# A change to a kernel

A Trainium2 kernel in Tile. Each change is traced through the code before it is run; then its result is given, and at the end why.

## The inputs

From the reference program:

~~~python
D_MODEL = 1024
BATCH = 1
SEQ = 256
DEPTH = 2
ATTN_HEADS = 16
HEAD_DIM = 64
ATTN_WIDTH = ATTN_HEADS * HEAD_DIM
IDX_HEADS = 8
IDX_DIM = 64
IDX_SCALE = (IDX_HEADS ** -0.5) * (IDX_DIM ** -0.5)
TOPK_MAX = 256
Q_BLOCK = 128
ROPE_THETA = 10000.0
D_INNER = 2 * D_MODEL
SSM_HEAD_DIM = 64
SSM_HEADS = D_INNER // SSM_HEAD_DIM
SSM_GROUPS = 4
HEADS_PER_GROUP = SSM_HEADS // SSM_GROUPS
D_STATE = 128
SSM_CONV = 4
SSM_CHUNK = 256
XBC_WIDTH = D_INNER + 2 * SSM_GROUPS * D_STATE
D_FF = 2816
FFN_CONV = 3
EPS = 1e-6
SPLITS = (ATTN_WIDTH, ATTN_WIDTH, ATTN_WIDTH, IDX_HEADS * IDX_DIM, IDX_DIM, IDX_HEADS,
          D_INNER, XBC_WIDTH, SSM_HEADS, D_MODEL, D_MODEL)
IN_WIDTH = sum(SPLITS)
SPLIT_POINTS = tuple(int(v) for v in np.cumsum(SPLITS)[:-1])
DEPTH_2 = 1
N_HEADS = D_MODEL // HEAD_DIM
N_MOBA = N_HEADS // 4
N_FOX = (N_HEADS - N_MOBA) // 2
N_DIL = N_HEADS - N_MOBA - N_FOX
N_ALIBI = N_MOBA + N_DIL
MOBA_BLOCK = 256
MOBA_TOPK = 3
MOBA_QCHUNK = 32
def setup_inputs(seed=0):
    out = dict(first_inputs(seed))
    for name, value in second_inputs(seed + 1).items():
        if name != "x":
            out[name + "_2"] = value
    return out
def setup_inputs(seed=0):
    import zlib
    import numpy as np
    out = dict(_drawn_inputs(seed))
    spreads = {}
    factors = {'q_norm_g': 7.449,
     'k_norm_g': 7.283,
     'ssm_conv_b': 8.0,
     'd_skip': 3.242,
     'ffn_conv_b': 8.0,
     'attn_norm_2': 2.978,
     'q_gain_2': 6.313,
     'k_gain_2': 6.254,
     'out_gain_2': 4.468,
     'mlp_norm_2': 3.542}
    for name, (base, spread) in spreads.items():
        noise = np.random.default_rng([zlib.crc32(name.encode()), seed]).standard_normal(out[name].shape)
        drawn = base * np.exp(spread * noise) if base else spread * noise
        out[name] = __import__('jax').numpy.asarray(drawn.astype(out[name].dtype))
    for name, factor in factors.items():
        out[name] = (out[name] * factor).astype(out[name].dtype)
    return out
~~~

## The kernel

This version passes the check below. Parts that the changes do not touch are left out, as marked.

~~~python
from contextlib import ExitStack
import numpy as np
import concourse.bass as bass
import concourse.tile as tile
from concourse import mybir
from concourse._compat import with_exitstack
F32 = mybir.dt.float32
F32R = mybir.dt.float32r
I32 = mybir.dt.int32
AF = mybir.ActivationFunctionType
OP = mybir.AluOpType
AX = mybir.AxisListType
P = 128
T = 256
TS = T + 2
D = 1024
KD = 8
# ... lines 18 to 26 left out
WB = 4
# ... lines 28 to 32 left out
N_FOX = 6
# ... lines 34 to 42 left out
def block_stack(ctx: ExitStack, tc: tile.TileContext, A, out, dbg=None):
    nc = tc.nc
    pool = ctx.enter_context(tc.tile_pool(name="sb", bufs=1))
    psum = ctx.enter_context(tc.tile_pool(name="ps", bufs=1, space=bass.MemoryType.PSUM))
    def sb(shape, tag, dtype=F32, bufs=1):
# ... lines 48 to 53 stand in the diff
    def show(name, ap):
        if dbg is not None and name in dbg:
            nc.gpsimd.dma_start(dbg[name], ap)
    def bc(ap, shape):
        return ap.broadcast_to(list(shape))
    kc = sb([P, 704], "kc")
    nc.sync.dma_start(kc, A["consts"])
    ident = kc[:, 0:128]
    tri_ones = kc[:, 128:384]
# ... lines 63 to 68 left out
    rows = sb([P, 390], "rows")
# ... lines 70 to 72 left out
    def constants():
        nc.sync.dma_start(rows, A["rows"].partition_broadcast(P))
        nc.sync.dma_start(par[1], A["par1"])
        nc.sync.dma_start(par2, A["par2"])
        V.tensor_copy(identr, ident)
        V.tensor_copy(onehotr, onehot)
        for o, lo in ((0, 0), (P, P), (T, 0)):
            V.tensor_scalar(maskr[:, o:o + P], tri_ones[:, lo:lo + P], -1.0, -NEG, op0=OP.add, op1=OP.mult)
# ... lines 81 to 86 left out
    def log1p_exp(u, shape, tag):
        a = sb(shape, tag + "a")
        z = sb(shape, tag + "z")
        q = sb(shape, tag + "q")
        V.scalar_tensor_tensor(a, u, -1.0, u, op0=OP.mult, op1=OP.max)
        S.activation(a, a, AF.Exp, scale=-1.0)
        V.tensor_scalar(z, a, 2.0, None, op0=OP.add)
        V.reciprocal(z, z)
        V.tensor_tensor(z, a, z, op=OP.mult)
        V.tensor_tensor(a, z, z, op=OP.mult)
        V.tensor_scalar(q, a, 1.0 / 15, None, op0=OP.mult)
        for k in (13, 11, 9, 7, 5, 3):
            V.scalar_tensor_tensor(q, q, 1.0 / k, a, op0=OP.add, op1=OP.mult)
        V.scalar_tensor_tensor(q, q, 1.0, z, op0=OP.add, op1=OP.mult)
        return q
# ... lines 102 to 121 left out
        V.tensor_scalar(half, ang, 0.5, None, op0=OP.mult)
        V.tensor_tensor(x2, half, half, op=OP.mult)
# ... lines 124 to 131 left out
        V.scalar_tensor_tensor(ps_, ps_, 1.0, half, op0=OP.add, op1=OP.mult)
# ... lines 133 to 137 left out
        V.scalar_tensor_tensor(sin, pc_, 1.0, ps_, op0=OP.add, op1=OP.mult)
        V.tensor_scalar(sin, sin, 2.0, None, op0=OP.mult)
        V.tensor_tensor(cos, ps_, ps_, op=OP.mult)
# ... lines 141 to 144 left out
    def rope_tables(g, scale, tag):
        cos, sin = trig["cos"], trig["sin"]
        ct = sb([P, 2, 64], tag + "c")
        st = sb([P, 2, 64], tag + "s")
        for t in range(2):
            if g is None:
                V.tensor_copy(ct[:, t, 0:32], cos[:, t])
                V.tensor_copy(ct[:, t, 32:64], cos[:, t])
                V.tensor_scalar(st[:, t, 0:32], sin[:, t], -1.0, None, op0=OP.mult)
                V.tensor_copy(st[:, t, 32:64], sin[:, t])
            else:
                V.scalar_tensor_tensor(ct[:, t, 0:32], cos[:, t], scale, g[:, 0:32], op0=OP.mult, op1=OP.mult)
                V.scalar_tensor_tensor(ct[:, t, 32:64], cos[:, t], scale, g[:, 32:64], op0=OP.mult, op1=OP.mult)
                V.scalar_tensor_tensor(st[:, t, 0:32], sin[:, t], -scale, g[:, 32:64], op0=OP.mult, op1=OP.mult)
                V.scalar_tensor_tensor(st[:, t, 32:64], sin[:, t], scale, g[:, 0:32], op0=OP.mult, op1=OP.mult)
        return ct, st
# ... lines 161 to 163 left out
    S.activation(ctmp, cact, AF.Tanh, scale=0.5)
    V.scalar_tensor_tensor(cact, ctmp, 1.0, cact, op0=OP.add, op1=OP.mult)
    class Stream:
        def __init__(self, ap):
            self.ap, self.at = ap, 0
        def load(self, n):
            raw = sb([P, 2048], "raw", bufs=RAW)
            nc.sync.dma_start(raw[:, 0:n], self.ap[:, self.at:self.at + n])
            self.at += n
            return raw
    def split(raw, n):
        wh = sb([P, 1024], "wh", F32R, WB)
        wl = sb([P, 1024], "wl", F32R, WB)
        S.copy(wh[:, 0:n], raw)
        V.tensor_tensor(wl[:, 0:n], raw, wh[:, 0:n].bitcast(F32), op=OP.subtract)
        return wh, wl
    def split_act(src, hi, lo):
        S.copy(hi, src)
        V.tensor_tensor(lo, src, hi.bitcast(F32), op=OP.subtract)
    def cm(ws, n_tiles, kt_n, xh, xl, evac):
        total, at = n_tiles * kt_n, 0
        acc = None
        while at < total:
            nb = min(16, total - at)
            raw = ws.load(nb * 128)
            for h0 in range(0, nb, 8):
                hb = min(8, nb - h0)
                wh, wl = split(raw[:, h0 * 128:(h0 + hb) * 128], hb * 128)
# ... lines 192 to 198 stand in the diff
                    TE.matmul(acc, wl[:, w], xh(k), start=False, stop=k == kt_n - 1)
                    if k == kt_n - 1:
                        evac(n, acc)
                    at += 1
                yield
    def tm(ws, width, xh, xl, evac):
        raw = ws.load(8 * width)
        acc = ps_mm()[:, 0:2 * width].rearrange("p (t n) -> p t n", t=2)
        for hf in range(2):
            wh, wl = split(raw[:, hf * 4 * width:(hf + 1) * 4 * width], 4 * width)
            for t in range(2):
                tk = slice(t * P, t * P + P)
                for j in range(4):
                    k = hf * 4 + j
                    w = slice(j * width, (j + 1) * width)
                    TE.matmul(acc[:, t], xh(k)[:, tk], wh[:, w], start=k == 0 and t == 0, stop=False)
                    TE.matmul(acc[:, t], xl(k)[:, tk], wh[:, w], start=False, stop=False)
                    TE.matmul(acc[:, t], xh(k)[:, tk], wl[:, w], start=False, stop=k == 7 and t == 1)
            if hf == 1:
                evac(acc)
            yield
    def first(ws, items, xh, xl, evacs):
# ... lines 221 to 227 stand in the diff
                m = min(part, per - k1)
                wh, wl = split(raw[:, k1 * total:(k1 + m) * total], m * total)
                for j in range(m):
                    k = k0 + k1 + j
                    o = j * total
                    for a, it in zip(acc, items):
                        w = slice(o, o + it[1])
                        o += it[1]
                        if it[0] == "c":
                            c = slice(0, it[2])
                            TE.matmul(a[0:it[1], c], wh[:, w], xh(k)[:, c], start=k == 0, stop=False)
                            TE.matmul(a[0:it[1], c], wh[:, w], xl(k)[:, c], start=False, stop=False)
                            TE.matmul(a[0:it[1], c], wl[:, w], xh(k)[:, c], start=False, stop=k == KD - 1)
                            continue
                        for t in range(2):
                            tk = slice(t * P, t * P + P)
                            b = a[:, t * it[1]:(t + 1) * it[1]]
                            TE.matmul(b, xh(k)[:, tk], wh[:, w], start=k == 0 and t == 0, stop=False)
                            TE.matmul(b, xl(k)[:, tk], wh[:, w], start=False, stop=False)
                            TE.matmul(b, xh(k)[:, tk], wl[:, w], start=False, stop=k == KD - 1 and t == 1)
                yield
        for a, it, ev in zip(acc, items, evacs):
            ev(a[0:it[1]] if it[0] == "c" else a[:, 0:2 * it[1]].rearrange("p (t n) -> p t n", t=2))
    def weave(dense, side):
        dense = list(dense)
        n = sum(d[1] for d in dense)
        done = at = 0
        for g, _ in dense:
            for _ in g:
                done += 1
                while at < len(side) and at * n < done * len(side):
                    side[at]()
                    at += 1
                background()
# ... lines 262 to 275 stand in the diff
            ada_work.pop(0)()
    mods = [sb([P, 48], f"mod{l}") for l in range(2)]
    gains = [sb([P, 16], f"gain{l}") for l in range(2)]
    def pcol(l, name):
        a, b = PC[name]
        return par[l][:, a:b]
    def ada_steps(l, tags=None):
        ws = Stream(A[f"ada{l}"])
        mod, gain = mods[l], gains[l]
        def step(i):
            def f():
                raw = sb([P, 2, 1024], tags[i], bufs=1) if tags else sb([P, 2, 1024], "raw", bufs=RAW)
                nc.sync.dma_start(raw.rearrange("p a b -> p (a b)"), ws.ap[:, i * 2048:(i + 1) * 2048])
                for j in range(2):
                    n = i + 8 * j if i < 8 else 2 * i + j
                    V.scalar_tensor_tensor(raw[:, j], raw[:, j], 0.5, cact, op0=OP.mult, op1=OP.mult,
                                           accum_out=mod[:, n:n + 1])
                if i < 8:
                    m, b_ = [x.rearrange("p (a b) -> p a b", b=8)[:, :, i] for x in (mod[:, 0:16], par[l][:, 0:16])]
                    V.tensor_tensor(m, m, b_, op=OP.add)
                    V.scalar_tensor_tensor(gain[:, i:i + 1], mod[:, 8 + i:9 + i], 1.0, pcol(l, "norm1_g")[:, i:i + 1],
                                           op0=OP.add, op1=OP.mult)
                    return
                s = slice(2 * i, 2 * i + 2)
                V.tensor_tensor(mod[:, s], mod[:, s], par[l][:, s], op=OP.add)
                if 16 <= i < 20:
                    c = 2 * i - 32
                    V.scalar_tensor_tensor(gain[:, 8 + c:10 + c], mod[:, s], 1.0, pcol(l, "norm2_g")[:, c:c + 2],
                                           op0=OP.add, op1=OP.mult)
            return f
        return [step(i) for i in range(24)]
    class Norm:
        def __init__(self, n, inv_n, keep=False):
            self.n, self.inv_n, self.seen, self.keep = n, inv_n, 0, keep
        def add(self, x):
            self.seen += 1
            sq = sb([P, T], "nacc" if self.seen == 1 else "t1k", bufs=2 if self.seen == 1 else 9)
# ... lines 313 to 319 left out
            ss = ps_sd()
# ... lines 321 to 328 left out
            pb = ps_sd()
            for t in range(2):
                TE.matmul(pb[:, t * P:(t + 1) * P], bc(y[:, t:t + 1], [P, P]), ident, start=True, stop=True)
            self.rows = pb[:, 0:T]
            if self.keep:
                self.rows = sb([P, T], "nrows")
                S.copy(self.rows, pb[:, 0:T])
    xT = sb([P, KD, T], "X")
    nc.scalar.dma_start(xT, A["xT"])
    class Normed:
        def __init__(self):
            self.h = sb([P, KD, T], "H0", F32R)
            self.l = sb([P, KD, T], "H1", F32R)
        def add(self, k, rows, gain, shift):
            a = sb([P, T], "t1k", bufs=9)
            V.scalar_tensor_tensor(a, xT[:, k], gain[:, k:k + 1], rows, op0=OP.mult, op1=OP.mult)
# ... lines 345 to 350 left out
        def all(self, rows, gain, shift):
            for k in range(KD):
                self.add(k, rows, gain, shift)
        def parts(self):
            return (lambda k: self.h[:, k]), (lambda k: self.l[:, k])
    class Scaled(Normed):
        def __init__(self, tags):
            self.h = sb([P, KD, TS], tags[0], F32R)
            self.l = sb([P, KD, TS], tags[1], F32R)
        def add(self, k, gain, shift):
# ... lines 361 to 364 left out
            if shift is not None:
                c = bc(shift[:, k:k + 1], [P, 2])
                V.tensor_copy(h[:, T:TS], c)
                V.tensor_tensor(l[:, T:TS], c, h[:, T:TS].bitcast(F32), op=OP.subtract)
    def behind(rows, shifted, ev, n):
        def f(acc):
            u = sb([P, T], "t1k", bufs=9)
            V.tensor_tensor(u, acc[:, 0:T], rows, op=OP.mult)
            if shifted:
                b = sb([P, 1], "sft", bufs=4)
                V.tensor_copy(b, acc[:, T:T + 1])
                S.activation(u, u, AF.Identity, bias=b)
# ... lines 377 to 391 stand in the diff
        t1 = res.rearrange("p t (h d) -> p t h d", d=HD)
        t2 = sb([P, 2, 256], "rp2", bufs=2)[:, :, 0:w].rearrange("p t (h d) -> p t h d", d=HD)
        def tab(x, lo, hi):
            return bc(x[:, :, lo:hi].unsqueeze(2), [P, 2, nh, hi - lo])
        V.tensor_tensor(t1, a4, tab(ct, 0, 64), op=OP.mult)
        V.tensor_tensor(t2[:, :, :, 0:32], a4[:, :, :, 32:64], tab(st, 0, 32), op=OP.mult)
        V.tensor_tensor(t2[:, :, :, 32:64], a4[:, :, :, 0:32], tab(st, 32, 64), op=OP.mult)
        G.tensor_tensor(t1, t1, t2, op=OP.add)
    def head_rstd(acc, nh, tok=None):
# ... lines 401 to 411 left out
        if tok is not None:
            V.tensor_tensor(y.rearrange("p (t h) -> p t h", t=2), y.rearrange("p (t h) -> p t h", t=2),
                            bc(tok.unsqueeze(2), [P, 2, nh]), op=OP.mult)
        return y
    def by_head(dst, src, r, nh):
        V.tensor_tensor(dst.rearrange("p t (h d) -> p t h d", d=HD),
                        src.rearrange("p t (h d) -> p t h d", d=HD),
                        bc(r.rearrange("p (t h) -> p t h", t=2).unsqueeze(3), [P, 2, nh, HD]), op=OP.mult)
    def softmax_steps(p, qt, kt, v, logits, o_evac):
        st = {}
        def scores():
# ... lines 423 to 425 left out
            for j in range(2):
                sc = ps_sd()
                hp = slice(j * HD, (j + 1) * HD)
                TE.matmul(sc[:, 0:P], qt[hp, 0:P], kt[hp, 0:P], start=True, stop=True)
                TE.matmul(sc[:, P:384], qt[hp, P:T], kt[hp, 0:T], start=True, stop=True)
                for t in range(2):
                    o, w = SPAN[t]
                    c = slice(2 * t + j, 2 * t + j + 1)
                    logits(p, t, j, sc[:, o:o + w], pr[:, j, o:o + w], nm[:, c], sm[:, c])
            rs = sb([P, 4], "rsm", bufs=3)
            V.reciprocal(rs, sm)
            for t in range(2):
                o, w = SPAN[t]
# ... lines 439 to 445 stand in the diff
            pb = ps_sd()
            for j in range(2):
                TE.transpose(pa[:, j * P:(j + 1) * P], pr[:, j, 0:P], ident)
            for i in range(2):
                for j in range(2):
                    TE.transpose(pb[:, (i * 2 + j) * P:(i * 2 + j + 1) * P],
# ... lines 452 to 457 stand in the diff
                rows_ = slice(j * HD, (j + 1) * HD)
                hc = slice(h * HD, (h + 1) * HD)
                TE.matmul(po[rows_, 0:P], v[:, 0, hc], pts[:, 0, j], start=True, stop=True)
# ... lines 461 to 467 stand in the diff
    def hi_tiles(n, tags):
        return [sb([P, T], f"Q{i}", F32R) for i in range(16)] + lo_tiles(n - 16, tags)
    def first_layer(l, norm, scaled):
        ws = Stream(A[f"w{l}"])
        mod, gain = mods[l], gains[l]
        rw = rows[:, l * 192:(l + 1) * 192]
        g1h = sb([P, 8], "g1h")
        nd = Normed()
        hh, hl = nd.parts()
        oa = None
        def ev_ga(n, acc):
            nonlocal oa
            if oa is None:
                oa = sb([P, KD, T], "O")
            S.activation(oa[:, n], acc, AF.Tanh, scale=0.5)
        if scaled is None:
            steps = ada_steps(0, ["S0", "S1", "M", "O", "B2", "B3", "S0", "S1"])
            g = first(ws, [("c", P, T)] * 4, hh, hl, [lambda acc, n=n: ev_ga(n, acc[:, 0:T]) for n in range(4)])
            for k in range(KD):
                steps[k]()
                nd.add(k, norm.rows, gain[:, 0:8], mod[:, 0:8])
                if k % 2 == 1:
                    next(g)
            run(g)
            constants()
            rotary()
        else:
            g = first(ws, [("c", P, TS)] * 4, *scaled.parts(),
                      [behind(norm.rows, True, ev_ga, n) for n in range(4)])
            for _ in range(4):
# ... lines 498 to 503 stand in the diff
        V.tensor_scalar(cbh, pcol(l, "conv_b"), 0.5, None, op0=OP.mult)
        qc, qs_ = rope_tables(rw[:, 64:128], -0.125, "rq")
        kc_, ks_ = rope_tables(rw[:, 128:192], 1.0, "rk")
        ic, is_ = rope_tables(None, 1.0, "ri")
        qk = [sb([P, T], f"Q{i}") for i in range(16)]
# ... lines 509 to 516 left out
            def f(acc):
                r = sb([P, 2, 256], "rp1", bufs=2)
                rope(acc, 4, ic, is_, r)
                transpose_heads(r, lambda p: iqt[:, 2 * i + p], 2)
            return f
        def ev_misc(acc):
# ... lines 523 to 527 left out
            V.tensor_tensor(dtu, acc[:, :, 72:104], bc(rw[:, 0:32].unsqueeze(1), [P, 2, 32]), op=OP.add)
        qr = [None] * 4
        def ev_q(i):
            def f(acc):
                qr[i] = head_rstd(acc, 4)
                x = sb([P, 2, 256], "rp1", bufs=2)
                rope(acc, 4, qc, qs_, x)
                transpose_heads(x, lambda p: qk[2 * i + p], 2)
            return f
        def ev_k(i):
            def f(acc):
                r = head_rstd(acc, 4)
                x = sb([P, 2, 256], "rp1", bufs=2)
                rope(acc, 4, kc_, ks_, x)
                by_head(x, x, r, 4)
                transpose_heads(x, lambda p: qk[8 + 2 * i + p], 2)
            return f
        def ev_v(i):
            def f(acc):
                S.copy(v[:, :, i * 256:(i + 1) * 256], acc)
            return f
        for i in range(2):
            run(tm(ws, 256, hh, hl, ev_iq(i)))
        run(tm(ws, 104, hh, hl, ev_misc))
        def group(i):
            for ev in (ev_q(i), ev_k(i), ev_v(i)):
                yield from tm(ws, 256, hh, hl, ev)
        run(group(0))
        work = [b3[:, 1920:2048], b3[:, 1664:1920]]
        def index_scores(h):
            def f():
                r = slice(h % 2 * HD, (h % 2 + 1) * HD)
                sc = ps_sd()
                TE.matmul(sc[:, 0:P], iqt[r, h // 2, 0:P], ikt[r, 0:P], start=True, stop=True)
                TE.matmul(sc[:, P:384], iqt[r, h // 2, P:T], ikt[r, 0:T], start=True, stop=True)
                rl = sb([P, 384], "rp2", bufs=2)
                S.activation(rl, sc[:, 0:384], AF.Relu)
                for t in range(2):
                    o, w = SPAN[t]
                    prev = cneg[:, T - w:T] if h == 0 else work[t]
                    V.scalar_tensor_tensor(work[t], rl[:, o:o + w], iw[:, t, h:h + 1], prev,
                                           op0=OP.mult, op1=OP.add)
            return f
        def keep(t):
            def f():
                o, w = SPAN[t]
                for _ in range(N_KEEP // 8):
                    m8 = sb([P, 8], "m8", bufs=2)
                    V.max(m8, work[t])
                    V.match_replace(work[t], m8, work[t], TAKEN)
                V.tensor_scalar(work[t], work[t], -2e38, -NEG, op0=OP.is_gt, op1=OP.mult)
                V.tensor_tensor(amask[:, o:o + w], work[t], cneg[:, T - w:T], op=OP.subtract)
# ... lines 580 to 583 left out
        def o_evac(p, po):
# ... lines 585 to 587 left out
        def logits(p, t, j, sc, dst, nm, sm):
            o, w = SPAN[t]
            h4 = 2 * p % 4 + j
            V.tensor_tensor_reduce(dst, sc, amask[:, o:o + w], qr[p // 2][:, 4 * t + h4:4 * t + h4 + 1], 3e38,
                                   op0=OP.add, op1=OP.min, accum_out=nm)
            S.activation(dst, dst, AF.Exp, scale=-1.0, bias=nm, accum_out=sm)
# ... lines 594 to 596 left out
        bcm = sb([P, KD, T], "M")
        def ev_xbc(n, acc):
            ch = n + 16 if n < 8 else n - 8
            dst = bcm[:, n] if n < 8 else xs[ch // 8][:, ch % 8]
            c = sb([P, T], "t1k", bufs=9)
# ... lines 602 to 605 left out
            th = sb([P, T], "t1k", bufs=9)
# ... lines 607 to 609 left out
            th = sb([P, T], "t1k", bufs=9)
# ... lines 611 to 614 left out
        weave([(group(i), 6) for i in range(1, 4)] + [(cm(ws, 24, 8, hh, hl, ev_xbc), 24)], side)
# ... lines 616 to 618 left out
        yh = []
        yl = []
        core = {}
        def steps_dt():
# ... lines 623 to 632 left out
            pc = ps_sd()
            TE.matmul(pc[0:64, 0:T], a2[:, 0].rearrange("p a b -> p (a b)"), tri_ones, start=True, stop=False)
            TE.matmul(pc[0:64, P:T], a2[:, 1].rearrange("p a b -> p (a b)"), tri_ones[:, 0:P], start=False, stop=True)
            csf = sb([64, T], "csf")
# ... lines 637 to 641 left out
            pn = ps_sd()
            for t in range(2):
                TE.transpose(pn[:, t * 32:(t + 1) * 32], csf[0:32, t * P:(t + 1) * P], ident[0:32, 0:32])
            ncs = sb([P, 2, 32], "ncs")
# ... lines 646 to 648 left out
            def f():
                pcb = ps_sd()
                TE.matmul(pcb[:, 0:T], bcm[:, g, 0:P], bcm[:, 4 + g], start=True, stop=True)
                TE.matmul(pcb[:, T:384], bcm[:, g, P:T], bcm[:, 4 + g, P:T], start=True, stop=True)
                cb = sb([P, 384], "rp1", bufs=2)
                S.copy(cb, pcb[:, 0:384])
                xd = sb([P, 2, 512], "PT", bufs=2)
                for t in range(2):
                    px = ps_sd()
                    for j in range(4):
                        c = 4 * g + j
                        TE.transpose(px[:, j * P:(j + 1) * P], xs[c // 8][:, c % 8, t * P:(t + 1) * P], ident)
                    V.tensor_tensor(xd[:, t].rearrange("p (h d) -> p h d", d=HD),
                                    px.rearrange("p (h d) -> p h d", d=HD),
                                    bc(core["dt"][:, t, 8 * g:8 * g + 8].unsqueeze(2), [P, 8, HD]), op=OP.mult)
                core.update(cb=cb, xd=xd)
            return f
        def pair(c):
            def f():
                py = ps_sd()
                for j in range(2):
                    h = 2 * c + j
                    pd = ps_sd()
                    TE.matmul(pd[:, 0:384], bc(onehotr[:, h:h + 1], [64, P]), core["cs2"], start=True, stop=False)
                    TE.matmul(pd[:, 0:384], identr, maskr, start=False, stop=True)
                    e = sb([P, 384], "rp2", bufs=2)
                    S.activation(e[:, 0:T], pd[:, 0:T], AF.Exp, bias=core["ncs"][:, 0, h:h + 1])
                    S.activation(e[:, T:384], pd[:, T:384], AF.Exp, bias=core["ncs"][:, 1, h:h + 1])
                    w = e
                    V.tensor_tensor(w, e, core["cb"], op=OP.mult)
                    r = slice(j * HD, (j + 1) * HD)
                    hc = slice((h % 8) * HD, (h % 8 + 1) * HD)
                    TE.matmul(py[r, 0:T], core["xd"][:, 0, hc], w[:, 0:T], start=True, stop=False)
                    TE.matmul(py[r, P:T], core["xd"][:, 1, hc], w[:, T:384], start=False, stop=True)
                x = xs[c // 8][:, c % 8]
                V.scalar_tensor_tensor(x, x, pcol(l, "d_skip")[:, c:c + 1], py[:, 0:T], op0=OP.mult, op1=OP.add)
            return f
        def group_end(g):
            def f():
                tiles = [xs[c // 8][:, c % 8] for c in range(4 * g, 4 * g + 4)]
                nm = Norm(4, 0.25 / 512)
                for x in tiles:
                    nm.add(x)
                pb = nm.rows
                if g % 2 == 0:
                    yl.append(sb([P, KD, T], ("B2", "B3")[g // 2], F32R))
                for c in range(4 * g, 4 * g + 4):
                    x = xs[c // 8][:, c % 8]
                    V.scalar_tensor_tensor(x, x, gs[:, c:c + 1], pb, op0=OP.mult, op1=OP.mult)
                    yh.append(sb([P, T], f"Q{c}", F32R))
                    split_act(x, yh[c], yl[c // 8][:, c % 8])
# ... lines 700 to 710 left out
        for g in range(2):
            side += [group_start(g)] + [pair(c) for c in range(4 * g, 4 * g + 4)]
# ... lines 713 to 716 left out
        weave([(cm(ws, 4, 8, hh, hl, lambda n, acc: ev_ga(4 + n, acc)), 4),
               (cm(ws, 8, 8, lambda k: ath[k], lambda k: atl[k], ev_oa), 8)], side)
        side = []
        for g in range(2, 4):
            side += [group_start(g)] + [pair(c) for c in range(4 * g, 4 * g + 4)]
        zgen = cm(ws, 16, 8, hh, hl, ev_z)
        for c in range(16):
            if c % 2 == 0 or c % 8 == 1:
                side.pop(0)()
# ... lines 726 to 729 left out
        for _ in zgen:
            pass
        if l == 0:
            show("oa", oa[:, 0]), show("y0", xs[0][:, 0]), show("dt", core["dt"]), show("ncs", core["ncs"])
        mh = sb([P, KD, T], "S0", F32R)
        ml = sb([P, KD, T], "S1", F32R)
        def ev_os(i):
            def f(n, acc):
                k = 2 * i + n
                b = sb([P, T], "t1k", bufs=9)
                V.scalar_tensor_tensor(b, tg[n], 1.0, acc, op0=OP.add, op1=OP.mult)
                G.tensor_tensor(oa[:, k], oa[:, k], b, op=OP.add)
                split_act(oa[:, k], mh[:, k], ml[:, k])
            return f
        for i in range(4):
            run(cm(ws, 2, 8, hh, hl, ev_gate))
            run(cm(ws, 2, 16, lambda k: yh[k], lambda k: yl[k // 8][:, k % 8], ev_os(i)))
        V.tensor_scalar(g1h, mod[:, 16:24], 0.5, None, op0=OP.mult)
        norm = Norm(KD, 1.0 / D, True)
        sc = Scaled(("M", "O"))
        def ev_out(n, acc):
# ... lines 751 to 757 stand in the diff
        hh, hl = nd.parts()
        fwh = sb([P, 22, 3], "fwh")
        fbh = sb([P, 22], "fbh")
        fw = pcol(l, "ffn_w").rearrange("p (a b) -> p a b", b=3)
        V.tensor_scalar(fwh, fw[:, 22:44], 0.5, None, op0=OP.mult)
# ... lines 763 to 765 left out
        def ev_up(n, acc):
            i, gate = divmod(n, 2)
            w3 = fwh[:, i] if gate else fw[:, i]
            b_ = fbh[:, i:i + 1] if gate else pcol(l, "ffn_b")[:, i:i + 1]
            c = sb([P, T], "t1k", bufs=9)
# ... lines 771 to 774 left out
            if not gate:
                val[0] = c
                return
            th = sb([P, T], "t1k", bufs=9)
# ... lines 779 to 783 left out
        g = first(ws, [("c", P, TS)] * 4, *sc.parts(), [behind(norm.rows, True, ev_up, n) for n in range(4)])
        for _ in range(4):
            next(g)
        nd.all(norm.rows, gain[:, 8:16], mod[:, 24:32])
        ph = hi_tiles(22, ("M",))
        pl = lo_tiles(22, ("B2", "B3", "S0"))
        run(g)
        run(cm(ws, 40, 8, hh, hl, lambda n, acc: ev_up(n + 4, acc)))
        norm2 = Norm(KD, 1.0 / D, True)
        sc = Scaled(("S1", "O"))
        def ev_down(n, acc):
            V.scalar_tensor_tensor(xT[:, n], acc, mod[:, 40 + n:41 + n], xT[:, n], op0=OP.mult, op1=OP.add)
            norm2.add(xT[:, n])
            if l == 0:
                sc.add(n, gains[1][:, 0:8], mods[1][:, 0:8])
            else:
                sc.add(n, par2[:, 0:8], None)
        pace(2)
        run(cm(ws, 8, 22, lambda k: ph[k], lambda k: pl[k], ev_down))
        show(f"x{l}", xT)
        return norm2, sc
    def second_layer(norm, sc):
# ... lines 806 to 808 left out
        ws = Stream(A["w2"])
        nd = Normed()
        hh, hl = nd.parts()
        qk = [sb([P, T], f"Q{i}") for i in range(16)]
# ... lines 813 to 816 left out
        fx = sb([P, 2, 6], "fx")
        def ev_qk(i, which, tok=None):
            def f(acc):
                r = head_rstd(acc, 4, tok)
                x = sb([P, 2, 256], "rp1", bufs=2)
                V.tensor_tensor(x, acc, bc(gains[:, which, i * 256:(i + 1) * 256].unsqueeze(1), [P, 2, 256]),
                                op=OP.mult)
                by_head(x, x, r, 4)
                transpose_heads(x, lambda p: qk[8 * which + 2 * i + p], 2)
            return f
        def ev_v(i, tok=None):
            def f(acc):
                dst = v[:, :, i * 256:(i + 1) * 256]
                if tok is None:
                    S.copy(dst, acc)
                    return
                for t in range(2):
                    S.activation(dst[:, t], acc[:, t], AF.Copy, scale=tok[:, t:t + 1])
            return f
        g = first(ws, [("t", 256)] * 3, *sc.parts(), [ev_qk(0, 0, norm.tok), ev_qk(0, 1, norm.tok), ev_v(0, norm.tok)])
        for _ in range(8):
            next(g)
        nd.all(norm.rows, par2[:, 0:8], None)
        run(g)
# ... lines 841 to 885 stand in the diff
        def logits(p):
            def f(p, t, j, sc, dst, nm, sm):
                h = 2 * p + j
                w = SPAN[t][1]
# ... lines 890 to 896 stand in the diff
                    return
                dil = h >= N_MOBA + N_FOX
                slope = SLOPES[h - N_MOBA - N_FOX] if dil else SLOPES[N_DIL + h]
                tab = dist_dil if dil else dist
                V.scalar_tensor_tensor(dst, tab[:, lo:T], slope, sc, op0=OP.mult, op1=OP.add)
                V.tensor_reduce(nm, dst, AX.X, OP.max, negate=True)
                if not dil:
                    S.activation(dst, dst, AF.Exp, bias=nm, accum_out=sm)
                else:
                    S.activation(dst, dst, AF.Exp, bias=nm)
                    V.scalar_tensor_tensor(dst, dst, 1.0, mult_dil[:, lo:T], op0=OP.mult, op1=OP.mult,
                                           accum_out=sm)
            return f
        og = sb([P, KD], "og")
        V.tensor_copy(og, par2[:, 8:16])
        V.tensor_scalar(og[:, 2:5], par2[:, 10:13], 0.5, None, op0=OP.mult)
        yh = [None] * KD
        yl = [None] * KD
        def group_norm(a, b):
            def f():
                nm = Norm(b - a, 1.0 / (128 * (b - a)))
                for k in range(a, b):
                    nm.add(y[:, k])
                for k in range(a, b):
                    V.scalar_tensor_tensor(y[:, k], y[:, k], og[:, k:k + 1], nm.rows, op0=OP.mult, op1=OP.mult)
                    if a == 2:
                        V.scalar_tensor_tensor(y[:, k], gf[:, k - 2], 1.0, y[:, k], op0=OP.add, op1=OP.mult)
                    yh[k] = sb([P, T], f"Q{k}", F32R)
# ... lines 925 to 938 stand in the diff
        def ev_out(n, acc):
# ... lines 940 to 946 stand in the diff
        ph = pl = None
        def ev_up(n, acc):
            r = sb([P, T], "t1k", bufs=9)
            S.activation(r, acc, AF.Relu)
            G.tensor_tensor(r, r, r, op=OP.mult)
            split_act(r, ph[n], pl[n])
        g = first(ws, [("c", P, T)] * 4, *sc.parts(), [behind(norm.rows, False, ev_up, n) for n in range(4)])
        for _ in range(4):
            next(g)
        nd.all(norm.rows, par2[:, 16:24], None)
        ph = hi_tiles(32, ("S0", "S1"))
        pl = lo_tiles(32, ("B2", "B3", "M", "O"))
        run(g)
        run(cm(ws, 28, 8, hh, hl, lambda n, acc: ev_up(n + 4, acc)))
# ... lines 961 to 963 left out
        run(cm(ws, 8, 32, lambda k: ph[k], lambda k: pl[k], ev_down))
    norm, scaled = Norm(KD, 1.0 / D, True), None
    for k in range(KD):
# ... lines 967 to 971 left out
def _cm(w, tiles=None):
    k, n = w.shape
    b = w.reshape(k // P, P, n // P, P).transpose(1, 2, 0, 3)
    if tiles is not None:
        b = b[:, tiles]
    return b.reshape(P, -1)
def _first(ws):
    return _tm(np.concatenate(ws, axis=1))
def _tm(w):
    return w.reshape(KD, P, -1).transpose(1, 0, 2).reshape(P, -1)
def _cols(v):
    return v.reshape(-1, P).T
def _pack_first(i, l):
    w = i["w_in"][l]
    ga, gm = w[:, 8808:9832], w[:, 9832:10856]
    parts = [_first([ga[:, 128 * n:128 * n + 128] for n in range(4)]), _tm(w[:, 3072:3328]), _tm(w[:, 3328:3584]),
             _tm(np.concatenate([w[:, 3584:3656], w[:, 8776:8808]], axis=1))]
    parts += [_tm(w[:, c + 256 * j:c + 256 * j + 256]) for j in range(4) for c in (0, 1024, 2048)]
    parts += [_cm(w[:, 5704:8776], list(range(16, 24)) + list(range(16)))]
    parts += [_cm(ga, [4, 5, 6, 7]), _cm(i["w_attn_o"][l])]
    parts.append(_cm(w[:, 3656:5704]))
# ... lines 993 to 1007 stand in the diff
    k = np.arange(P)
    q = np.arange(P)[:, None]
    z = np.zeros((P, 704), np.float32)
    z[:, 0:128] = np.eye(P)
# ... lines 1012 to 1025 left out
def _layout(i):
    i = {k: np.asarray(v) for k, v in i.items()}
    a = {}
    a["consts"], a["tables"] = _consts()
    a["xT"] = np.ascontiguousarray(i["x"][0].T.reshape(KD, P, T).transpose(1, 0, 2))
    a["c"] = i["c"]
    a["pos"] = np.ascontiguousarray(i["positions"].reshape(2, P).T)
    rows = []
    order = [n for k in range(8) for n in (k, 8 + k)] + list(range(16, 48))
    for l in range(2):
# ... lines 1036 to 1043 left out
        rows += [i["dt_bias"][l], i["a_log"][l], i["q_norm_g"][l], i["k_norm_g"][l]]
    rows.append(i["b_forget_2"][0])
    a["rows"] = np.concatenate(rows)[None]
# ... lines 1047 to 1049 left out
    return {k: np.ascontiguousarray(v) for k, v in a.items()}
def kernel(**inputs):
    import concourse.bacc as bacc
    from concourse.bass_utils import run_bass_kernel_spmd
    nc = bacc.Bacc("TRN2", target_bir_lowering=False, num_devices=1)
    arrays = _layout(inputs)
    aps = {k: nc.dram_tensor(k, v.shape, mybir.dt.from_np(v.dtype), kind="ExternalInput").ap()
           for k, v in arrays.items()}
    out = nc.dram_tensor("out", (P, KD, T), F32, kind="ExternalOutput").ap()
# ... lines 1059 to 1063 left out
~~~

## The check

Each version is built for the chip and then run in the instruction-level simulator with its race detector on. The run must end, and the outputs must be finite and agree with the reference within bounds. A version can fail by a data race, a semaphore race, a deadlock, NaN or inf, wrong values, a read of memory that it has not written, or a refusal by the build. The simulator fills memory that was never written with NaN and refuses most reads of bytes that still belong to an earlier tile. Tile gives a tile its slot at its first write; tiles of one tag take their slots in the order in which the code first writes them, while other ready work may be reordered; a deadlock over slots is found when the kernel is built. The race detector takes semaphore waits and drains, with what follows from them, as order. Queue order serves between TensorE's matmuls and transposes, except in the row-tile case below; on another engine it does not order a compute instruction's write after an earlier compute instruction's read, whatever the distance. It also counts as data races, when nothing orders them, two engines on one PSUM bank and 32-partition quadrant, reads included; two matmuls from different row tiles of one tiling mode into one bank and quadrant; and two Pool instructions in which different Q7 cores both read or both write the same 16 partitions, the cores being counted from each operand's start partition. A wait on an engine's compute instruction covers its earlier compute instructions. Most reads of SBUF or PSUM bytes last written under another tensor's name are refused, padding included.

## Change 1, to the kernel above

~~~diff
--- before.py
+++ after.py
@@ -48,6 +48,10 @@
         return pool.tile(list(shape), dtype, tag=tag, name=tag, bufs=bufs)
     def ps_mm():
         return psum.tile([P, 512], F32, tag="mm", name="mm", bufs=4)
+    wide = {"on": False, "n": 0}
+    def ps_acc():
+        wide["n"] += 1
+        return ps_sd() if wide["on"] and wide["n"] % 2 else ps_mm()
     def ps_sd():
         return psum.tile([P, 512], F32, tag="sd", name="sd", bufs=4)
     V, S, G, TE = nc.vector, nc.scalar, nc.gpsimd, nc.tensor
@@ -192,7 +196,7 @@
                 for b in range(hb):
                     n, k = divmod(at, kt_n)
                     if k == 0:
-                        acc = ps_mm()[:, 0:T]
+                        acc = ps_acc()[:, 0:T]
                     w = slice(b * 128, b * 128 + 128)
                     TE.matmul(acc, wh[:, w], xh(k), start=k == 0, stop=False)
                     TE.matmul(acc, wh[:, w], xl(k), start=False, stop=False)
@@ -221,7 +225,7 @@
         total = sum(i[1] for i in items)
         per = min(KD, 2048 // total)
         part = max(1, 1024 // total)
-        acc = [ps_mm() for _ in items]
+        acc = [ps_acc() for _ in items]
         for k0 in range(0, KD, per):
             raw = ws.load(per * total)
             for k1 in range(0, per, part):
@@ -262,14 +266,27 @@
         while at < len(side):
             side[at]()
             at += 1
-    def run(g):
+    def run(g, items=()):
+        items, n = list(items), 0
         for _ in g:
+            n += 1
             background()
+            while items and items[0][0] <= n:
+                items.pop(0)[1]()
+        for i in items:
+            i[1]()
     ada_work = []
     tick = {"n": 0.0, "per": 1.0}
     def pace(per):
         tick.update(n=0.0, per=per)
+    later = []
+    def defer(steps, f):
+        later.append([steps, f])
     def background():
+        for d in later:
+            d[0] -= 1
+        while later and later[0][0] <= 0:
+            later.pop(0)[1]()
         tick["n"] += 1
         if ada_work and tick["n"] >= tick["per"]:
             tick["n"] -= tick["per"]
@@ -377,15 +394,14 @@
             ev(n, u)
         return f
     def transpose_heads(src, dst, n_pairs):
-        for p0 in range(0, n_pairs, 2):
-            m = min(2, n_pairs - p0)
+        def f():
             pt = ps_sd()
-            for j in range(m):
+            for j in range(n_pairs):
                 for t in range(2):
-                    TE.transpose(pt[:, j * T + t * P: j * T + (t + 1) * P],
-                                 src[:, t, (p0 + j) * P:(p0 + j + 1) * P], ident)
-            for j in range(m):
-                S.copy(dst(p0 + j), pt[:, j * T:(j + 1) * T])
+                    TE.transpose(pt[:, j * T + t * P: j * T + (t + 1) * P], src[:, t, j * P:(j + 1) * P], ident)
+            for j in range(n_pairs):
+                S.copy(dst(j), pt[:, j * T:(j + 1) * T])
+        defer(3, f)
     def rope(acc, nh, ct, st, res):
         a4 = acc.rearrange("p t (h d) -> p t h d", d=HD)
         w = nh * HD
@@ -439,7 +455,7 @@
                 for j in range(2):
                     S.activation(pr[:, j, o:o + w], pr[:, j, o:o + w], AF.Copy, scale=rs[:, 2 * t + j:2 * t + j + 1])
             st["pr"] = pr
-        def values():
+        def turned():
             pr = st["pr"]
             pts = sb([P, 3, 2, P], "PT", bufs=2)
             pa = ps_sd()
@@ -452,6 +468,9 @@
                                  pr[:, j, P + i * P:2 * P + i * P], ident)
             S.copy(pts[:, 0].rearrange("p j n -> p (j n)"), pa[:, 0:T])
             S.copy(pts[:, 1:3].rearrange("p i j n -> p (i j n)"), pb)
+            st["pts"] = pts
+        def values():
+            pts = st["pts"]
             po = ps_sd()
             for j in range(2):
                 h = 2 * p + j
@@ -461,7 +480,7 @@
                 TE.matmul(po[rows_, P:T], v[:, 0, hc], pts[:, 1, j], start=True, stop=False)
                 TE.matmul(po[rows_, P:T], v[:, 1, hc], pts[:, 2, j], start=False, stop=True)
             o_evac(p, po[:, 0:T])
-        return [scores, values]
+        return [scores, turned, values]
     def lo_tiles(n, tags):
         big = [sb([P, KD, T], g_, F32R) for g_ in tags]
         return [big[i // 8][:, i % 8] for i in range(n)]
@@ -498,6 +517,7 @@
                 next(g)
             nd.all(norm.rows, gain[:, 0:8], mod[:, 0:8])
             run(g)
+        wide["on"] = False
         cwh = sb([P, 24, 4], "cwh")
         cbh = sb([P, 24], "cbh")
         V.tensor_scalar(cwh.rearrange("p a b -> p (a b)"), pcol(l, "conv_w"), 0.5, None, op0=OP.mult)
@@ -751,7 +771,10 @@
             V.scalar_tensor_tensor(xT[:, n], acc, g1h[:, n:n + 1], xT[:, n], op0=OP.mult, op1=OP.add)
             norm.add(xT[:, n])
             sc.add(n, gain[:, 8:16], mod[:, 24:32])
-        run(cm(ws, 8, 8, lambda k: mh[:, k], lambda k: ml[:, k], ev_out))
+        wide["on"] = True
+        run(first(ws, [("c", P, T)] * 4, lambda k: mh[:, k], lambda k: ml[:, k],
+                  [lambda acc, n=n: ev_out(n, acc[:, 0:T]) for n in range(4)]))
+        run(cm(ws, 4, 8, lambda k: mh[:, k], lambda k: ml[:, k], lambda n, acc: ev_out(n + 4, acc)))
         if l == 0:
             show("x_mid", xT)
         nd = Normed()
@@ -841,45 +864,53 @@
         gf = sb([P, 3, T], "O")
         def ev_g(n, acc):
             S.activation(gf[:, n], acc, AF.Tanh, scale=0.5)
+        wide["on"] = False
+        gate = {}
         raw = ws.load(48)
         wh, wl = split(raw[:, 0:48], 48)
-        acc = ps_mm()[0:6, 0:T]
-        for k in range(KD):
-            w = slice(6 * k, 6 * k + 6)
-            TE.matmul(acc, wh[:, w], hh(k), start=k == 0, stop=False)
-            TE.matmul(acc, wh[:, w], hl(k), start=False, stop=False)
-            TE.matmul(acc, wl[:, w], hh(k), start=False, stop=k == 7)
-        ft = sb([6, T], "t1k", bufs=9)
-        S.copy(ft, acc)
-        pf = ps_sd()
-        for t in range(2):
-            TE.transpose(pf[:, t * 6:(t + 1) * 6], ft[:, t * P:(t + 1) * P], ident[0:6, 0:6])
-        V.tensor_tensor(fx, pf[:, 0:12].rearrange("p (t h) -> p t h", t=2),
-                        bc(rows[:, 384:390].unsqueeze(1), [P, 2, 6]), op=OP.add)
-        def group(i):
-            for ev in (ev_qk(i, 0), ev_qk(i, 1), ev_v(i)):
-                yield from tm(ws, 256, hh, hl, ev)
-        q = log1p_exp(fx, [P, 2, 6], "lf")
-        lf = sb([P, 2, 32], "lf32")
-        V.memset(lf, 0.0)
-        lfm = sb([P, 2, 6], "lfm")
-        V.tensor_scalar(lfm, fx, 0.0, None, op0=OP.min)
-        V.scalar_tensor_tensor(lf[:, :, 0:6], q, -2.0, lfm, op0=OP.mult, op1=OP.add)
-        pc = ps_sd()
-        TE.matmul(pc[0:32, 0:T], lf[:, 0], tri_ones, start=True, stop=False)
-        TE.matmul(pc[0:32, P:T], lf[:, 1], tri_ones[:, 0:P], start=False, stop=True)
-        cum = sb([32, T], "csf")
-        S.copy(cum, pc[0:32, 0:T])
-        pn = ps_sd()
-        for t in range(2):
-            TE.transpose(pn[:, t * 32:(t + 1) * 32], cum[:, t * P:(t + 1) * P], ident[0:32, 0:32])
-        cumt = sb([P, 2, 32], "ncs")
-        V.tensor_copy(cumt.rearrange("p a b -> p (a b)"), pn[:, 0:64])
-        fmask = sb([P, N_FOX, T], "M")
-        for h in range(N_FOX):
+        def forget_logits():
+            acc = ps_sd()[0:6, 0:T]
+            for k in range(KD):
+                w = slice(6 * k, 6 * k + 6)
+                TE.matmul(acc, wh[:, w], hh(k), start=k == 0, stop=False)
+                TE.matmul(acc, wh[:, w], hl(k), start=False, stop=False)
+                TE.matmul(acc, wl[:, w], hh(k), start=False, stop=k == 7)
+            ft = sb([6, T], "t1k", bufs=9)
+            S.copy(ft, acc)
+            gate["ft"] = ft
+        def forget_log():
             pf = ps_sd()
-            TE.matmul(pf[:, 0:T], bc(ident[0:32, h:h + 1], [32, P]), cum, start=True, stop=True)
-            V.tensor_copy(fmask[:, h], pf[:, 0:T])
+            for t in range(2):
+                TE.transpose(pf[:, t * 6:(t + 1) * 6], gate["ft"][:, t * P:(t + 1) * P], ident[0:6, 0:6])
+            V.tensor_tensor(fx, pf[:, 0:12].rearrange("p (t h) -> p t h", t=2),
+                            bc(rows[:, 384:390].unsqueeze(1), [P, 2, 6]), op=OP.add)
+            q = log1p_exp(fx, [P, 2, 6], "lf")
+            lf = sb([P, 2, 32], "lf32")
+            V.memset(lf, 0.0)
+            lfm = sb([P, 2, 6], "lfm")
+            V.tensor_scalar(lfm, fx, 0.0, None, op0=OP.min)
+            V.scalar_tensor_tensor(lf[:, :, 0:6], q, -2.0, lfm, op0=OP.mult, op1=OP.add)
+            gate["lf"] = lf
+        def forget_sums():
+            lf = gate["lf"]
+            pc = ps_sd()
+            TE.matmul(pc[0:32, 0:T], lf[:, 0], tri_ones, start=True, stop=False)
+            TE.matmul(pc[0:32, P:T], lf[:, 1], tri_ones[:, 0:P], start=False, stop=True)
+            cum = sb([32, T], "csf")
+            S.copy(cum, pc[0:32, 0:T])
+            gate["cum"] = cum
+        def forget_tables():
+            cum = gate["cum"]
+            pn = ps_sd()
+            for t in range(2):
+                TE.transpose(pn[:, t * 32:(t + 1) * 32], cum[:, t * P:(t + 1) * P], ident[0:32, 0:32])
+            gate["cumt"] = sb([P, 2, 32], "ncs")
+            V.tensor_copy(gate["cumt"].rearrange("p a b -> p (a b)"), pn[:, 0:64])
+            gate["mask"] = sb([P, N_FOX, T], "M")
+            for h in range(N_FOX):
+                pf = ps_sd()
+                TE.matmul(pf[:, 0:T], bc(ident[0:32, h:h + 1], [32, P]), cum, start=True, stop=True)
+                V.tensor_copy(gate["mask"][:, h], pf[:, 0:T])
         y = sb([P, KD, T], "S0")
         def o_evac(p, po):
             S.copy(y[:, p], po)
@@ -890,7 +921,7 @@
                 lo = T - w
                 if N_MOBA <= h < N_MOBA + N_FOX:
                     f_ = h - N_MOBA
-                    V.scalar_tensor_tensor(dst, sc, cumt[:, t, f_:f_ + 1], fmask[:, f_, 0:w],
+                    V.scalar_tensor_tensor(dst, sc, gate["cumt"][:, t, f_:f_ + 1], gate["mask"][:, f_, 0:w],
                                            op0=OP.add, op1=OP.subtract)
                     V.tensor_tensor_reduce(dst, dst, cneg[:, lo:T], -1.0, 3e38, op0=OP.add, op1=OP.min, accum_out=nm)
                     S.activation(dst, dst, AF.Exp, scale=-1.0, bias=nm, accum_out=sm)
@@ -925,14 +956,18 @@
                     yl[k] = sb([P, T], f"Q{8 + k}", F32R)
                     split_act(y[:, k], yh[k], yl[k])
             return f
-        def pairs(a, b):
-            return [f for p in range(a, b) for f in softmax_steps(p, qk[p], qk[8 + p], v, logits(p), o_evac)]
-        weave([(group(1), 6)], pairs(0, 2))
-        weave([(group(2), 6)], pairs(2, 4) + [group_norm(0, 2)])
-        weave([(group(3), 6)], pairs(4, 6))
-        weave([(cm(ws, 3, 8, hh, hl, ev_g), 3)], pairs(6, 8))
-        group_norm(2, 5)()
-        group_norm(5, 8)()
+        def group_steps():
+            for i, evs in ((1, (0, 1)), (2, (0, 1)), (1, (2,)), (3, (0, 1)), (2, (2,)), (3, (2,))):
+                for e in evs:
+                    yield from tm(ws, 256, hh, hl, ev_v(i) if e == 2 else ev_qk(i, e))
+            yield from cm(ws, 3, 8, hh, hl, ev_g)
+        pair = [softmax_steps(p, qk[p], qk[8 + p], v, logits(p), o_evac) for p in range(8)]
+        at = {0: (2, 4, 5), 1: (4, 6, 7), 2: (8, 11, 12), 3: (9, 12, 13), 4: (12, 17, 18), 5: (14, 18, 19),
+              6: (18, 19, 20), 7: (19, 20, 21)}
+        items = [(at[p][i], pair[p][i]) for p in range(8) for i in range(3)]
+        items += [(1, forget_logits), (2, forget_log), (4, forget_sums), (5, forget_tables),
+                  (9, group_norm(0, 2)), (21, group_norm(2, 5)), (22, group_norm(5, 8))]
+        run(group_steps(), sorted(items, key=lambda x: x[0]))
         show("y2", y)
         norm = Norm(KD, 1.0 / D, True)
         sc = Scaled(("S1", "O"))
@@ -940,7 +975,10 @@
             V.tensor_tensor(xT[:, n], acc, xT[:, n], op=OP.add)
             norm.add(xT[:, n])
             sc.add(n, par2[:, 16:24], None)
-        run(cm(ws, 8, 8, lambda k: yh[k], lambda k: yl[k], ev_out))
+        wide["on"] = True
+        run(first(ws, [("c", P, T)] * 4, lambda k: yh[k], lambda k: yl[k],
+                  [lambda acc, n=n: ev_out(n, acc[:, 0:T]) for n in range(4)]))
+        run(cm(ws, 4, 8, lambda k: yh[k], lambda k: yl[k], lambda n, acc: ev_out(n + 4, acc)))
         show("x2", xT)
         nd = Normed()
         hh, hl = nd.parts()
@@ -993,15 +1031,16 @@
     for j in range(4):
         parts += [_cm(gm, [2 * j, 2 * j + 1]), _cm(i["w_ssm_o"][l], [2 * j, 2 * j + 1])]
     up = i["w_up"][l]
-    parts += [_cm(i["w_out"][l]), _first([up[:, 128 * n:128 * n + 128] for n in (0, 22, 1, 23)]),
+    parts += [_first([i["w_out"][l][:, 128 * n:128 * n + 128] for n in range(4)]), _cm(i["w_out"][l], [4, 5, 6, 7]), _first([up[:, 128 * n:128 * n + 128] for n in (0, 22, 1, 23)]),
               _cm(up, [t for n in range(2, 22) for t in (n, 22 + n)]), _cm(i["w_down"][l])]
     return np.concatenate(parts, axis=1)
 def _pack_second(i):
     w = i["w_in_2"][0]
     parts = [_first([w[:, c:c + 256] for c in (0, 1024, 2048)]), _tm(w[:, 3072:3078])]
-    parts += [_tm(w[:, c + 256 * j:c + 256 * j + 256]) for j in range(1, 4) for c in (0, 1024, 2048)]
+    parts += [_tm(w[:, 1024 * c + 256 * j:1024 * c + 256 * j + 256])
+              for j, cs in ((1, (0, 1)), (2, (0, 1)), (1, (2,)), (3, (0, 1)), (2, (2,)), (3, (2,))) for c in cs]
     up = i["w_up_2"][0]
-    parts += [_cm(w[:, 3078:3462]), _cm(i["w_out_2"][0]), _first([up[:, 128 * n:128 * n + 128] for n in range(4)]),
+    parts += [_cm(w[:, 3078:3462]), _first([i["w_out_2"][0][:, 128 * n:128 * n + 128] for n in range(4)]), _cm(i["w_out_2"][0], [4, 5, 6, 7]), _first([up[:, 128 * n:128 * n + 128] for n in range(4)]),
               _cm(up, list(range(4, 32))), _cm(i["w_down_2"][0])]
     return np.concatenate(parts, axis=1)
 def _consts():
~~~

### Trace

1. The diff, hunk by hunk.
- `ps_acc` alternates PSUM tags "mm" and "sd" (4 bufs each) while `wide["on"]`. `cm` and `first` use it.
- `run(g, items)` calls side items by step number. `defer` queues closures that `background()` counts down.
- `transpose_heads` wraps its transposes and copies in `f` and calls `defer(3, f)`.
- `softmax_steps` is split into scores, turned and values, with `st["pts"]` (tag "PT", bufs 2) between the last two.
- `wide["on"]` is set False after the first layer's `first`, True before `ev_out` in both layers, and False in the second layer before the gate.
- `w_out` is consumed by `first` (4 tiles) and then `cm` (4 tiles), and is repacked to match.
- The second layer's forget gate becomes four closures that share a dict `gate`.
- The second layer's weaves become `group_steps()` with a table `at`. `_pack_second` is reordered.

2. `ps_acc`. Could accumulators starve "sd"? With wide on, the four tiles of `first` split two and two. That leaves two "sd" slots for `Norm`'s `ss` and `pb`. Each is one 512-column fp32 tile, a whole 2 KiB bank, so no bank is shared. The 4 + 4 buffers fill the 8 banks as before. `acc[:, 0:T]` gives 256 columns, which is legal for one matmul.

3. `w_out` packing. `first` with `[("c", P, T)] * 4` has total 512, per = min(8, 4) = 4 and part = 2. It loads 4 × 512 = 2048 columns per k0 and 4096 in all. `_first` of four 128-wide slices lays out 8 × 512 = 4096 columns, k-major. Then `_cm(..., [4, 5, 6, 7])` supplies 32 blocks for `cm(ws, 4, 8, ...)`. The orders agree, and `ev_out(n + 4, acc)` takes the right index.

4. `_pack_second` against `group_steps`. Both iterate `((1, (0, 1)), (2, (0, 1)), (1, (2,)), (3, (0, 1)), (2, (2,)), (3, (2,)))`. Column `1024 * c + 256 * j` matches q for c = 0, k for c = 1 and v for c = 2. The 48 gate columns are still loaded before these, by `raw = ws.load(48)`. This closes.

5. Deferral in the first layer. `tm` yields twice, and the evacuation happens in its second step.
- `ev_iq(0)` defers at count 3, and the `background()` after that step makes it 2.
- The next `tm` makes it 1, then runs `ev_iq(1)`, then makes it 0, so the transposes are issued there.
- Two "rp1" tiles are pending at most, equal to bufs=2.
- In `group(0)`, q evacuates at step 2 and is turned after step 4; k evacuates at step 4 and is turned after step 6. `run(group(0))` therefore ends with Q0, Q1, Q8 and Q9 issued.
- The side list's construction (lines 594 to 596) and part of `ev_misc` are not printed. No fault is drawn from them.

6. `values` after `turned`. `st["pts"]` is written by the two `S.copy` lines in `turned` before `values` fetches it. In the second layer at most two scored pairs are unturned at once: p2 and p3 from step 9 to step 11, p4 and p5 from step 14. At step 12 the sorted order is p2.values, p3.turned, p4.scores, so "PT" also holds two. The buffer count of `pr` is in left-out lines.

7. Later pairs in the second layer, counted in steps of `group_steps`.
- q1 evacuates at 2 and is turned at 4; k1 evacuates at 4 and is turned at 6. p2.scores is at 8 and p3.scores at 9.
- q2 is turned at 8 and k2 at 10. p4.scores is at 12 and p5.scores at 14.
- q3 is turned at 14 and k3 at 16. p6.scores is at 18.
- v1 is written at 10 and p2.values is at 12; v2 at 16 and p4.values at 18; v3 at 18 and p6.values at 20.
- `gate["mask"]` and `gate["cumt"]` are set at 5, before the first forgetting head (head 4, p2) at 8.
- `gf` is complete at step 21, before `group_norm(2, 5)` in its sorted place at 21.

All of these close.

8. Pair 0 and pair 1 take group 0 from `first(ws, [("t", 256)] * 3, ...)`. Who issues the transposes into `qk[0]` and `qk[8]`, and when?
- In `first`, total = 768, per = 2048 // 768 = 2 and part = 1024 // 768 = 1. There are four k0 trips with two yields each, 8 yields in all.
- `for _ in range(8): next(g)` consumes all eight without calling `background()`.
- The following `run(g)` resumes after the last yield, runs `ev(...)` for q0, k0 and v0, and meets the generator's end. The loop body never runs, so `background()` is called zero times.
- `later` then holds q0 and k0, each at count 3. The printed lines from there to `run(group_steps(), ...)` call neither `background` nor any drain of `later`.

9. The first trips of `run(group_steps(), ...)`.
- n = 1: `background()` takes both counts to 2. `forget_logits` runs.
- n = 2: the generator has just run `ev_qk(1, 0)`, which defers a third closure. `background()` takes q0 and k0 to 1, and neither is popped. Then `items[0][0] <= n` calls p0.scores, since `at[0] = (2, 4, 5)`.
- p0.scores issues `TE.matmul(sc[:, 0:P], qt[hp, 0:P], kt[hp, 0:P], ...)` with qt = `qk[0]` and kt = `qk[8]`.
- n = 3: the counts reach 0, and only now do `S.copy(dst(j), pt[...])` into Q0, Q1, Q8 and Q9 enter the program.

10. Could reordering rescue that read? The matmul precedes the copies in code order, so a dependency tracker sees a write after a read, not a read after a write. `qk` comes from a fresh `sb([P, T], f"Q{i}")`, and a tile gets its slot only at its first write. At the matmul the new Q0 has no writer under its name; the bytes under that tag last belonged to the first layer's tiles. Semaphores inserted for hazards cannot supply a producer that follows in program order. The read is of unwritten or foreign data.

11. The same early trips also put a third "rp1" tile (q1's x, at step 2) before the transposes of q0's x. Could the slots deadlock? q0's transposes do not consume q1's x, and other ready work may be reordered, so slot order alone does not form a cycle. p0.scores, however, sits before Q0's copies as a reader without a writer, so a build stop around that tile is the second possibility.

12. Weighing. The packing, accumulator tags, step table for pairs 1 to 7 and forget-gate closures hold on the printed lines. Pair 0's scores at step 2 against a countdown that reaches zero at step 3 is certain on every schedule. The forecast is a failure by reading `qk[0]` and `qk[8]` before they are written, with a deadlock at build as the less likely form of the same fault.

Verdict before the run: it reads memory that it has not written, or goes out of bounds (chance of passing: 4 in 100).

### Result

The version read memory that it had not written, or went out of bounds.

~~~text
RuntimeError: Attempt to read data for sbuf tensor Q0_15867 (id: 1972) accessed memory that's potentially conflicting with
  - Q0_13607 (line 48, id: 1707)
~~~

## Trying a fix

Step 8 of the trace, completed by steps 9 and 10, found it. `Q0_15867` is `qk[0]` of the second layer, read by pair 0's scores at step 2; `Q0_13607`, the earlier tile of that tag, still holds the bytes. Its copies enter at step 3.

~~~diff
--- before.py
+++ after.py
@@ -963,5 +963,5 @@
             yield from cm(ws, 3, 8, hh, hl, ev_g)
         pair = [softmax_steps(p, qk[p], qk[8 + p], v, logits(p), o_evac) for p in range(8)]
-        at = {0: (2, 4, 5), 1: (4, 6, 7), 2: (8, 11, 12), 3: (9, 12, 13), 4: (12, 17, 18), 5: (14, 18, 19),
+        at = {0: (3, 4, 5), 1: (4, 6, 7), 2: (8, 11, 12), 3: (9, 12, 13), 4: (12, 17, 18), 5: (14, 18, 19),
               6: (18, 19, 20), 7: (19, 20, 21)}
         items = [(at[p][i], pair[p][i]) for p in range(8) for i in range(3)]
~~~

At step 3 `background()` issues the deferred copies before `run` calls pair 0's scores, so `qk[0]` and `qk[8]` have their writers first. Pair 0 is still turned at 4, before pair 1 is scored. The third "rp1" tile still comes before the transposes that free a slot, but those do not depend on it. The remaining risk is a race or a wrong value that the stopped run hid. Chance of passing: 80 in 100.

The patched version passed the check.

The run confirms that scoring pair 0 at step 3 suffices: `run` calls `background()` before the items of that step. The patched version was not run on a chip. The patch cures the fault and gives up one step of lead for pair 0's scores. The deferral and the rest of the table stay. Draining `later` before `run(group_steps(), ...)` is another place to mend; no run tested it.

## Why change 1 failed

The rule comes from the code and the message: a write emitted after a read cannot feed it. Before the change `transpose_heads` made its copies itself, so the `run(g)` that evacuated group 0 also wrote its tiles, ahead of every softmax step.

By the code a chip would be harmed too (not run): pair 0 would multiply stale bytes.

The trace in hindsight. The forecast was right, by the real cause. Steps 8 and 9 decided it, and step 10 predicted the foreign bytes that the message names.

Step 6 is false in "PT" "also holds two": by its own order p2's values precede p3's turned at step 12, so one is live.

Step 11's and step 12's doubt over a build stop is settled: the failing version was built. The third "rp1" tile also stands in the patched version, where q1 still evacuates at step 2 and q0 turns at step 3.

Steps 5 and 6 left the side list, part of `ev_misc` and the buffer count of `pr` to left-out lines.

To carry over. When a change defers writes by a count of scheduler calls, count which loops really make those calls, including a generator already advanced past its last yield, and compare the step of each write with the step of its first reader.
